# A change to a kernel

A Trainium2 kernel in Tile. Each change is traced through the code before it is run; then its result is given, and at the end why.

## The inputs

From the reference program:

~~~python
D_MODEL = 2048
BATCH = 1
SEQ = 512
DEPTH = 1
PLE_DIM = 256
HEAD_DIM = 128
ATTN_HEADS = 8
RET_HEADS = 8
ATTN_WIDTH = ATTN_HEADS * HEAD_DIM
RET_WIDTH = RET_HEADS * HEAD_DIM
MIX_WIDTH = ATTN_WIDTH + RET_WIDTH
IN_COLS = 3 * ATTN_WIDTH + 4 * RET_WIDTH
D_FF = -(-(8 * D_MODEL) // (3 * 256)) * 256
MOBA_BLOCK = 256
MOBA_TOPK = 3
MOBA_Q_CHUNK = 32
RET_CHUNK = 128
ROPE_THETA = 10000.0
RMS_EPS = 1e-6
NEG_INF = -1e30
kernel_name = "hymba_moba_retnet_hybrid_layer"
_drawn_inputs = setup_inputs
def setup_inputs(seed: int = 0) -> dict:
    key = jax.random.key(seed)
    ks = jax.random.split(key, 20)
    f32 = jnp.float32
    nrm = lambda k, shape, fan: jax.random.normal(k, shape, f32) * (fan ** -0.5)
    gain = lambda k, shape: 1.0 + 0.05 * jax.random.normal(k, shape, f32)
    return {
        "x": jax.random.normal(ks[0], (BATCH, SEQ, D_MODEL), f32),
        "p": jax.random.normal(ks[1], (DEPTH, BATCH, SEQ, PLE_DIM), f32),
        "g_mix": gain(ks[2], (DEPTH, D_MODEL)),
        "w_in": nrm(ks[3], (DEPTH, D_MODEL, IN_COLS), D_MODEL),
        "q_norm": gain(ks[4], (DEPTH, HEAD_DIM)),
        "k_norm": gain(ks[5], (DEPTH, HEAD_DIM)),
        "g_ret": gain(ks[6], (DEPTH, RET_WIDTH)),
        "w_o": nrm(ks[7], (DEPTH, MIX_WIDTH, D_MODEL), MIX_WIDTH),
        "g_ffn": gain(ks[8], (DEPTH, D_MODEL)),
        "w_gate": nrm(ks[9], (DEPTH, D_MODEL, D_FF), D_MODEL),
        "w_up": nrm(ks[10], (DEPTH, D_MODEL, D_FF), D_MODEL),
        "w_down": nrm(ks[11], (DEPTH, D_FF, D_MODEL), D_FF),
        "g_ple": gain(ks[12], (DEPTH, D_MODEL)),
        "w_ple_gate": nrm(ks[13], (DEPTH, D_MODEL, D_MODEL), D_MODEL),
        "b_ple_gate": 0.01 * jax.random.normal(ks[14], (DEPTH, D_MODEL), f32),
        "w_ple_proj": nrm(ks[15], (DEPTH, PLE_DIM, D_MODEL), PLE_DIM),
    }
def setup_inputs(seed=0):
    import zlib
    import numpy as np
    out = dict(_drawn_inputs(seed))
    spreads = {}
    factors = {'q_norm': 8.0, 'k_norm': 8.0, 'g_ret': 2.746, 'g_ple': 23.881, 'b_ple_gate': 200.0}
    for name, (base, spread) in spreads.items():
        noise = np.random.default_rng([zlib.crc32(name.encode()), seed]).standard_normal(out[name].shape)
        drawn = base * np.exp(spread * noise) if base else spread * noise
        out[name] = __import__('jax').numpy.asarray(drawn.astype(out[name].dtype))
    for name, factor in factors.items():
        out[name] = (out[name] * factor).astype(out[name].dtype)
    return out
~~~

## The kernel

This version passes the check below. Parts that the changes do not touch are left out, as marked.

~~~python
import math
from contextlib import ExitStack
import numpy as np
import concourse.bass as bass
import concourse.tile as tile
from concourse import mybir
from concourse._compat import with_exitstack
F32 = mybir.dt.float32
F32R = mybir.dt.float32r
BF16 = mybir.dt.bfloat16
AF = mybir.ActivationFunctionType
ALU = mybir.AluOpType
AX = mybir.AxisListType
P = 128
T = 512
D = 2048
NB = T // P
NC = D // P
NS = D // 512
HD = 128
NPAIR = 4
DFF = 5632
FS = DFF // 512
EPS = 1e-6
NEG = -1e30
SCALE = 1.0 / math.sqrt(HD)
@with_exitstack
def layer_kernel(ctx, tc, x, xT, pT, g_mix, wqk, w_vg, qk_norm, g_ret, w_ow, g_ffn,
# ... lines 29 to 31 left out
    PSUM = bass.MemoryType.PSUM
    def pool(name, bufs=1, side="left", **kw):
        return tc.tile_pool(name=name, bufs=bufs, side=side, reuse_waits="tile", **kw)
    consts = ctx.enter_context(tc.tile_pool(name="consts", bufs=1))
    stat = ctx.enter_context(tc.tile_pool(name="stat", bufs=4))
    rawq = ctx.enter_context(tc.tile_pool(name="rawq", bufs=4))
    wq = ctx.enter_context(tc.tile_pool(name="wq", bufs=3))
    tp_p = ctx.enter_context(tc.tile_pool(name="tp_p", bufs=2, space=PSUM))
    dram = ctx.enter_context(tc.tile_pool(name="dram", bufs=1, space=bass.MemoryType.DRAM))
    def split(H, L, src, scale=None):
        if scale is None:
            nc.scalar.activation(H, src, AF.Copy)
            nc.vector.tensor_tensor(L, src, H.bitcast(F32), op=ALU.subtract)
        else:
            nc.scalar.activation(H, src, AF.Copy, scale=scale)
            nc.vector.scalar_tensor_tensor(L, src, scale, H.bitcast(F32),
                                           op0=ALU.mult, op1=ALU.subtract)
    in_order = [False]
    def matmul(*args, **kw):
        ins = nc.tensor.matmul(*args, **kw)
        if in_order[0]:
            tc.keep_in_program_order(ins)
    def transpose(o, a):
        ins = nc.tensor.transpose(o, a, ident)
        if in_order[0]:
            tc.keep_in_program_order(ins)
    def mm3(o, aH, aL, bH, bL, start, stop, goes_on=False):
        matmul(o, aH, bH, start=start, stop=False, skip_group_check=goes_on)
        matmul(o, aH, bL, start=False, stop=False, skip_group_check=goes_on)
        matmul(o, aL, bH, start=False, stop=stop, skip_group_check=goes_on)
    def sub(o, a, b):
        nc.vector.tensor_tensor(o, a, b, op=ALU.subtract)
    def plus(o, a, b):
        nc.vector.tensor_tensor(o, a, b, op=ALU.add)
    def power(dst, src, n):
        nc.gpsimd.tensor_tensor(dst, src, neghalf[:, :1].to_broadcast([P, n]), op=ALU.pow)
    def rstd_of(ssq, r):
        nc.vector.tensor_reduce(r, ssq, axis=AX.X, op=ALU.add)
        nc.vector.tensor_scalar(r, r, 1.0 / D, EPS, op0=ALU.mult, op1=ALU.add)
        power(r, r, NB)
    def over_partitions(r):
        tp = tp_p.tile([P, T], F32, name="tp", tag="tp")
        for b in range(NB):
            transpose(tp[:, b * P:(b + 1) * P], r[:, b:b + 1].to_broadcast([P, P]))
        return tp
    ident = consts.tile([P, P], F32)
    neghalf = consts.tile([P, 1], F32)
    gm = consts.tile([P, NC], F32)
    gf = consts.tile([P, NC], F32)
    gp = consts.tile([P, NC], F32)
    gr = consts.tile([P, 8], F32)
    nc.vector.memset(neghalf, -0.5)
    nc.scalar.dma_start(gm, g_mix)
    ssq = [stat.tile([P, NB, NS], F32, name=f"ssq{i}", bufs=1) for i in range(3)]
    rstd = [stat.tile([P, NB], F32, name=f"rstd{i}", bufs=1) for i in range(3)]
    ORDER = ["1", "5", "6", "3", "7", "2", "4"]
    def kept(name, n):
        return {p: dram.tile([P, n + 2 if p == "4" and n == 4 else n, 2, 256], F32R, name=f"{name}_{p}")
                for p in ORDER}
    KG = [8, 8, 6]
# ... lines 92 to 95 left out
    xd = [[dram.tile([P, NS, T], F32, name=f"x{i}_{b}") for b in range(NB)] for i in range(4)]
    ppd = [dram.tile([P, NS, T], F32, name=f"pp_{b}") for b in range(NB)]
    vd = [dram.tile([P, NB, 2, 1024], F32R, name=f"v_{i}") for i in range(2)]
    sgd = dram.tile([P, NB, 1024], F32, name="sg")
    BANK = {"1": "X", "5": "Z", "6": "Y", "3": "Z", "7": "Y", "2": "X", "4": "Y"}
    OPENS = "1564"
    SOURCE = {"1": "11", "5": "11", "6": "11", "3": "22", "7": "12", "2": "21", "4": "11"}
    QUARTER = {"3": (0, 1), "7": (1, 1), "2": (0, 0), "4": (1, 0)}
# ... lines 104 to 106 left out
    pools = {}
    def later(n, fn):
        due.setdefault(now[0] + n, []).append(fn)
    def run(before=lambda i: None):
        i = -3
        while i < len(steps) or due:
            now[0] = i
            before(i)
            for n, act in ((2, "extract"), (3, "add"), (0, "multiply")):
                if 0 <= i + n < len(steps):
                    g, p, u = steps[i + n]
                    getattr(g, act)(p, u)
            for fn in due.pop(i, []):
                fn()
            i += 1
        steps.clear()
    def ev_tile(tag, bufs=2, shape=(P, T), name=None, dt=F32):
        return pools["ev"].tile(list(shape), dt, name=name or tag, tag=tag, bufs=bufs)
    def factors(a0, a1, sink):
        lo, hi = slice(0, 256), slice(256, 512)
        t = [ev_tile("t", 2, (P, 2, 256)) for _ in range(2)]
        s1, s2, s3, s4 = t[0][:, 0], t[0][:, 1], t[1][:, 0], t[1][:, 1]
        made = {"1": a0[:, lo], "5": s1, "6": s2, "3": s4, "7": s3, "2": a1[:, lo], "4": a1[:, hi]}
        first = {"5": lambda: sub(s1, a0[:, hi], a1[:, hi]), "6": lambda: sub(s2, a0[:, lo], s1),
                 "3": lambda: sub(s4, a1[:, lo], s2), "7": lambda: sub(s3, a1[:, hi], s2)}
        for p in ORDER:
            if p in first:
                first[p]()
            H, L, end = sink(p)
            split(H, L, made[p])
            end()
    def into(tiles, k):
        return lambda p: (tiles[p][:, k, 0, :], tiles[p][:, k, 1, :], lambda: None)
    def spill(where, k, wait=1):
        def sink(p):
            o = ev_tile("o", 4, (P, 2, 256), dt=F32R)
            store = lambda: nc.sync.dma_start(where[p][:, k].bitcast(F32), o.bitcast(F32))
            return o[:, 0, :], o[:, 1, :], lambda: later(wait, store) if wait else store()
        return sink
    def factor_tile(p):
        return pools.get("s" + p, pools["s"]).tile(
            [P, 8, 2, 256], F32R, name="s" + p, tag="s" + p)
    def reload(tiles, where, n, wait={}):
        def go(p):
            tiles[p] = factor_tile(p)
            nc.sync.dma_start(tiles[p][:, :n].bitcast(F32), where[p][:, :n].bitcast(F32))
            if n == 4 and p == "4":
                nc.sync.dma_start(tiles[p][:, 6:].bitcast(F32), where[p][:, 4:].bitcast(F32))
        return lambda p: later(wait[p], lambda: go(p)) if p in wait else go(p)
    class Group:
        def __init__(self, src, units, tiles, evac, order=None, after=lambda p: None, ready=lambda p, u: None):
            self.src, self.units, self.tiles, self.evac = src, units, tiles, evac
            self.after, self.ready = after, ready
            self.raw, self.bank, self.w, self.next = {}, {}, {}, None
            self.left = {p: len(units) for p in ORDER}
            steps.extend((self, p, u) for p, u in
                         (order or [(p, u) for p in ORDER for u in range(len(units))]))
        def load(self, q, u):
            t = rawq.tile([P, 2, T], F32, name="raw", tag={"11": "l1", "12": "bd"}.get(q, "c"))
            nc.sync.dma_start(t, self.src(int(q[0]) - 1, int(q[1]) - 1, self.units[u]))
            self.raw[q, u] = t
        def load_next(self, q, u):
            if self.next is not None:
                n, m = len(self.units), len(self.next.units)
                for v in [u] + (list(range(n, m)) if u == n - 1 else []):
                    if v < m:
                        self.next.load(q, v)
        def add(self, p, u):
            r = lambda q: self.raw[q, u]
            if p == "5":
                plus(r("11"), r("11"), r("12"))
            elif p == "6":
                plus(r("11"), r("11"), r("22"))
            elif p == "7":
                plus(r("12"), r("12"), r("22"))
                self.load("21", u)
            elif p == "4":
                plus(r("11"), r("11"), r("21"))
                self.load_next("22", u)
        def extract(self, p, u):
            wh = wq.tile([P, 2, T], F32R, name="wh", tag="wh")
            wl = wq.tile([P, 2, T], F32R, name="wl", tag="wl")
            split(wh, wl, self.raw[SOURCE[p], u])
            self.w[p, u] = wh, wl
            if p == "4":
                self.load_next("11", u)
            elif p == "7":
                self.load_next("12", u)
            self.ready(p, u)
        def multiply(self, p, u):
# ... lines 197 to 199 left out
            if first:
                self.bank[k] = [pools.get("chain" + k, pools["chain"]).tile([P, T], F32, name=k + str(b), tag=k + str(b))
# ... lines 202 to 213 left out
    def chained(groups):
        for a, b in zip(groups, groups[1:]):
            a.next = b
        for q in ("11", "12", "22"):
            for u in range(len(groups[0].units)):
                groups[0].load(q, u)
    def evacuate(finish, ahead=None):
        def evac(g, p):
            X, Y, Z = (g.bank.get(k) for k in "XYZ")
            quarter = QUARTER.get(p)
            early = [ahead(*quarter, b) if quarter and ahead else None for b in range(2)]
            def go():
                if p == "1":
                    g.e1 = [ev_tile("e1") for _ in range(2)]
                elif p == "5":
                    g.e5 = [ev_tile("e5") for _ in range(2)]
                elif p == "6":
                    g.v = [ev_tile("v") for _ in range(2)]
                for b in range(2):
                    if p == "1":
                        nc.scalar.activation(g.e1[b], X[b], AF.Copy)
                    elif p == "5":
                        nc.scalar.activation(g.e5[b], Z[b], AF.Copy)
                    elif p == "6":
                        sub(g.v[b], Y[b], g.e1[b])
                    elif p == "3":
                        plus(g.v[b], Z[b], g.v[b])
                        finish(*quarter, b, g.v[b], early[b])
                    elif p == "7":
                        sub(g.e1[b], Y[b], g.e1[b])
                        plus(g.e5[b], g.e5[b], g.e1[b])
                        finish(*quarter, b, g.e5[b], early[b])
                    elif p == "2":
                        finish(*quarter, b, X[b], early[b])
                    elif p == "4":
                        sub(g.e1[b], Y[b], g.e1[b])
                        finish(*quarter, b, g.e1[b], early[b])
            later(1 if p == "5" else 2, go)
        return evac
    def chunk_of(get, k):
        tp = tp_p.tile([P, T], F32, name="tp", tag="tp")
        for b in range(NB):
            transpose(tp[:, b * P:(b + 1) * P], get(b)[:, k * P:(k + 1) * P])
        return tp
    def to_factors(get, k0, sink, gain=None):
        tps = [chunk_of(get, k) for k in (k0, k0 + 1)]
        a1 = ev_tile("A")
        if gain is None:
            nc.scalar.activation(a1, tps[1], AF.Copy)
            factors(tps[0], a1, sink)
        else:
            a0 = ev_tile("A")
            nc.scalar.activation(a0, tps[0], AF.Copy, scale=gain(k0))
            nc.scalar.activation(a1, tps[1], AF.Copy, scale=gain(k0 + 1))
            factors(a0, a1, sink)
    def residual(n, i, units, old, new, turn):
        outs = {}
        def ahead(th, nh, b):
            t = ev_tile("g", 4, name="xin")
            nc.sync.dma_start(t, old(2 * th + b, 2 * n + nh))
            return t
        def finish(th, nh, b, part, t):
            tb = 2 * th + b
            s = 2 * n + nh
            o = t if (th, nh) == (0, 0) else part
            plus(o, part, t)
            later(1, lambda: nc.sync.dma_start(new(tb, s), o))
            if turn is None:
                return
            j, gain, where, tiles = turn
            sq = ev_tile("A", name="sq")
            nc.scalar.activation(sq, o, AF.Square, accum_out=ssq[j][:, tb, s:s + 1])
            outs[tb, nh] = o
            if len([k for k in outs if k[1] == nh]) < NB:
                return
            for u in range(2):
# ... lines 290 to 294 left out
                wait = 1 + 2 * u if n == 0 else units - 2 + u if nh else 1 + u
                later(wait, lambda u=u, sink=sink: to_factors(
                    lambda b: outs[b, nh], 2 * u, sink, lambda c: gain[:, 4 * s + c:4 * s + c + 1]))
            if n == 1 and nh == 0:
# ... lines 299 to 304 left out
    h = hp.tile([P, NC, 2, T], F32R, name="h", tag="h")
# ... lines 306 to 315 left out
    pools["chain"] = chain_ctx.enter_context(pool("chain", space=PSUM))
    zeros = ev_tile("o", 4, name="zeros", dt=BF16)
    nc.vector.memset(zeros, 0.0)
    warm = ev_tile("v", name="warm")
    nc.scalar.activation(warm[:, :P], zeros[:, :P], AF.Copy)
    idle = tp_p.tile([P, T], F32, name="tp", tag="tp")
    for _ in range(10):
        nc.tensor.matmul(idle, zeros[:, :P], zeros, start=True, stop=True)
    class Plain:
        def __init__(self):
            self.raw, self.w = {}, {}
            steps.extend((self, "q", u) for u in range(NC // 2))
        def load(self, u):
            self.raw[u] = rawq.tile([P, 2, T], F32, name="raw", tag="l1" if u < 4 else "c")
            nc.sync.dma_start(self.raw[u], wqk[0, u])
        def add(self, p, u):
            pass
        def extract(self, p, u):
            self.w[u] = [wq.tile([P, 2, T], F32R, name=n, tag=n) for n in ("wh", "wl")]
            split(*self.w[u], self.raw[u])
        def multiply(self, p, u):
            if u == 0:
                self.acc = [pools["chain"].tile([P, T], F32, name=k, tag=k) for k in ("Y0", "Y1", "Z0", "Z1")]
            wh, wl = self.w.pop(u)
            for b in range(NB):
                at = slice(b * P, (b + 1) * P)
                for c in range(2):
                    k = 2 * u + c
                    mm3(self.acc[b], h[:, k, 0, at], h[:, k, 1, at], wh[:, c, :], wl[:, c, :], k == 0, k == NC - 1)
            if u == NC // 2 - 1:
                later(1, self.evac)
        def evac(self):
            for b in range(NB):
                t = ev_tile("o", 4, name="z0")
                nc.scalar.activation(t, self.acc[b], AF.Copy)
                nc.sync.dma_start(zd[b], t)
    zd = [dram.tile([P, T], F32, name=f"z_{b}") for b in range(NB)]
    first = Plain()
    def h_chunk(k, tag="o", bufs=4):
        t = ev_tile(tag, bufs, name="x")
        nc.sync.dma_start(t, xT[k * P:(k + 1) * P, :])
        nc.scalar.activation(t, t, AF.Copy, scale=gm[:, k:k + 1])
        return t
    def first_factors(k):
        a = [h_chunk(2 * k + c, ("e1", "e5")[c], 2) for c in range(2)]
        lo, hi = slice(0, 256), slice(256, 512)
        t = [ev_tile("v", name="t", shape=(P, 2, 256)) for _ in range(2)]
        s1, s2, s3, s4 = t[0][:, 0], t[0][:, 1], t[1][:, 0], t[1][:, 1]
        sub(s1, a[0][:, hi], a[1][:, hi])
        sub(s2, a[0][:, lo], s1)
        split(s_h["5"][:, k, 0, :], s_h["5"][:, k, 1, :], s1)
        split(s_h["6"][:, k, 0, :], s_h["6"][:, k, 1, :], s2)
        sub(s4, a[1][:, lo], s2)
        sub(s3, a[1][:, hi], s2)
        split(s_h["3"][:, k, 0, :], s_h["3"][:, k, 1, :], s4)
        split(s_h["7"][:, k, 0, :], s_h["7"][:, k, 1, :], s3)
    def values(i):
        def finish(th, nh, b, part, _):
            tb = 2 * th + b
            H = ev_tile("o", 4, name="vH", dt=F32R)
            L = ev_tile("o", 4, name="vL", dt=F32R)
            split(H, L, part, rstd[0][:, tb:tb + 1])
            for k, t in enumerate((H, L)):
                later(1, lambda k=k, t=t: nc.sync.dma_start(
                    vd[i][:, tb, k, nh * T:(nh + 1) * T].bitcast(F32), t.bitcast(F32)))
        return evacuate(finish)
    def gates():
        def finish(th, nh, b, part, _):
            tb = 2 * th + b
            s = ev_tile("o", 4, name="sg") if (th, nh) == (0, 0) else part
            nc.scalar.activation(s, part, AF.Silu, scale=rstd[0][:, tb:tb + 1])
            later(1, lambda: nc.sync.dma_start(sgd[:, tb, nh * T:(nh + 1) * T], s))
        return evacuate(finish)
    kinds = [values(0), values(1), gates()]
# ... lines 390 to 392 left out
    nc.sync.dma_start(gf, g_ffn)
    nc.sync.dma_start(gp, g_ple)
    nc.sync.dma_start(gr, g_ret)
    def beside(i):
        if -2 <= i < NC // 2 - 2:
            for k in (2 * i + 4, 2 * i + 5):
                t = h_chunk(k)
                split(h[:, k, 0, :], h[:, k, 1, :], t)
            first.load(i + 2)
        if 4 <= i < 4 + NC // 2:
            first_factors(i - 4)
        for at, q in ((3, "11"), (6, "12"), (8, "22")):
            if at <= i < at + 4:
                groups[0].load(q, i - at)
        if 7 <= i < 23:
            b, s = divmod(i - 7, NS)
            t = ev_tile("o", 4, name="xn")
            nc.sync.dma_start(t, x[b * P:(b + 1) * P, s * T:(s + 1) * T])
            sq = ev_tile("o", 4, name="sq")
            nc.scalar.activation(sq, t, AF.Square, accum_out=ssq[0][:, b, s:s + 1])
        elif i == 23:
            rstd_of(ssq[0], rstd[0])
    run(beside)
    s_ctx.close()
    ev_ctx.close()
    chain_ctx.close()
    mix_ctx = ctx.enter_context(ExitStack())
    ap = mix_ctx.enter_context(pool("ap", side="right"))
    pools["ev"] = ev2 = mix_ctx.enter_context(pool("ev_mix", side="right"))
    acc_ctx = ctx.enter_context(ExitStack())
# ... lines 423 to 426 left out
    slot = [0]
    pieces = {}
    def at_slot(n, fn):
        pieces.setdefault(slot[0] + n, []).append(fn)
    def tick():
        slot[0] += 1
        for fn in pieces.pop(slot[0], []):
            fn()
    def rp_tile(name, shape=(P, T)):
        return ev2.tile(list(shape), F32, name=name, tag="rp", bufs=4)
    def rm_tile(name, shape=(P, T), dt=F32):
        return ev2.tile(list(shape), dt, name=name, tag="rm", bufs=4)
    hT = [(h[:, k, 0, :], h[:, k, 1, :]) for k in range(NC)]
    tags = ["l1", "bd", "c"]
    stream = [wqk[i, u] for i in range(1, 2 * NPAIR) for u in range(NC // 2)] + [pT] + [w_pp[n] for n in range(NS)]
    ready = []
    def weights():
        while stream and len(ready) < (3 if len(stream) > NS - 1 else 2):
            tags.append(tags.pop(0))
            raw = rawq.tile([P, 2, T], F32, name="raw", tag=tags[0])
            wh = wq.tile([P, 2, T], F32R, name="wh", tag="wh")
            wl = wq.tile([P, 2, T], F32R, name="wl", tag="wl")
            nc.sync.dma_start(raw, stream.pop(0))
            split(wh, wl, raw)
            ready.append((wh, wl))
        return ready.pop(0)
    def projection(rows):
        accs = [acc_p.tile([P, T], F32, name="acc", tag="acc") for _ in range(4)]
        for u in range(NC // 2):
            wh, wl = weights()
            for f in range(4):
                tick()
                at = slice(f * P, (f + 1) * P)
                for c in range(2):
                    k = 2 * u + c
                    H, L = hT[k]
                    if rows:
                        mm3(accs[f], H[:, at], L[:, at], wh[:, c, :], wl[:, c, :], k == 0, k == NC - 1)
                    else:
                        mm3(accs[f], wh[:, c, at], wl[:, c, at], H, L, k == 0, k == NC - 1)
        return accs
    sides = ap.tile([P, 3, P], F32, name="sides", tag="dec")
    mask, gain = sides[:, 0, :], sides[:, 1:, :]
    nc.sync.dma_start(mask, mask_c)
    nc.sync.dma_start(gain, bass.AP(tensor=qk_norm.tensor, offset=qk_norm.offset,
                                    ap=[[0, P], [HD, 2], [1, HD]]))
    nc.vector.tensor_scalar(gain[:, 0, :], gain[:, 0, :], SCALE, None, op0=ALU.mult)
    tab = []
    tabs = [ap.tile([P, 2, NB, HD], F32, name="rope", tag=tag) for tag in ("rope", "rope2")]
    cs, sn = rm_tile("cs", (P, NB, HD)), rm_tile("sn", (P, NB, HD))
    nc.sync.dma_start(cs, rope_c[:, 0])
    nc.sync.dma_start(sn, rope_c[:, 1])
    for s in range(2):
        nc.vector.tensor_tensor(tabs[0][:, s], cs, gain[:, s:s + 1, :].to_broadcast([P, NB, HD]), op=ALU.mult)
        for u in range(2):
            here, there = slice(u * 64, u * 64 + 64), slice(64 - u * 64, 128 - u * 64)
            nc.vector.tensor_tensor(tabs[1][:, s, :, here], sn[:, :, here],
                                    gain[:, s:s + 1, there].to_broadcast([P, NB, 64]), op=ALU.mult)
    rstd1 = rstd[0]
    rstd1sq = stat.tile([P, NB], F32, name="rstd1sq", bufs=1)
    nc.vector.tensor_tensor(rstd1sq, rstd1, rstd1, op=ALU.mult)
    def load_ropeT():
        t = ap.tile([P, 2, T], F32, name="ropeT", tag="rope")
        nc.sync.dma_start(t, ropeT_c)
        bc = rp_tile("bc")
        nc.scalar.activation(bc, over_partitions(rstd1), AF.Copy)
        nc.vector.tensor_tensor(t, t, bc[:, None, :].to_broadcast([P, 2, T]), op=ALU.mult)
        tab.append(t)
    def qk_pair():
        H = ap.tile([P, T], F32R, name="qkH", tag="qkH", bufs=4)
        L = ap.tile([P, T], F32R, name="qkL", tag="qkL", bufs=4)
        return H, L
    def v_of(i):
        v = ap.tile([P, NB, 2, 256], F32R, name="v", tag="v")
        j = i % NPAIR
        for b in range(NB):
            nc.sync.dma_start(v[:, b].bitcast(F32), vd[i // NPAIR][:, b, :, j * 256:(j + 1) * 256].bitcast(F32))
        return v
    def p_tiles():
        PH = ap.tile([P, 1664], F32R, name="PH", tag="PH")
        PL = ap.tile([P, 1664], F32R, name="PL", tag="PL")
        return PH, PL
    def weighted(v, ps, j):
        PH, PL = ps
        hd = slice(j * HD, (j + 1) * HD)
        o = at_p.tile([P, T], F32, name="at", tag="at")
        for kb in range(NB):
            q0 = min(kb, 2) * P
            at = slice(384 * kb + q0, 384 * kb + T)
            mm3(o[:, q0:], v[:, kb, 0, hd], v[:, kb, 1, hd], PH[:, at], PL[:, at], kb == 0, kb == NB - 1)
        return o
    def qk_attn(i):
        made, norms = [], []
        def evac(b, acc):
            z = rp_tile("z", (P, 2, 2, HD))
            m = rm_tile("m", (P, 2, 2, 2, HD // 2))
            a4 = acc.rearrange("p (s h d) -> p s h d", s=2, h=2)
            a5 = acc.rearrange("p (s h u e) -> p s h u e", s=2, h=2, u=2)
            cs, sn = tabs
            nc.vector.tensor_tensor(z, a4, cs[:, :, b, None, :].to_broadcast([P, 2, 2, HD]), op=ALU.mult)
            half = HD // 2
            for u in range(2):
                nc.vector.tensor_tensor(m[:, :, :, u], a5[:, :, :, 1 - u],
                                        sn[:, :, b, None, u * half:(u + 1) * half].to_broadcast([P, 2, 2, half]),
                                        op=ALU.mult)
            ms = stat.tile([P, 4], F32, name="ms")
            sq = rm_tile("sq")
            for j in range(4):
                nc.scalar.activation(sq[:, j * HD:(j + 1) * HD], acc[:, j * HD:(j + 1) * HD],
                                     AF.Square, accum_out=ms[:, j:j + 1])
            nc.vector.tensor_scalar(ms, ms, rstd1sq[:, b:b + 1], 1.0 / HD, op0=ALU.mult, op1=ALU.mult)
            nc.vector.tensor_scalar(ms, ms, EPS, None, op0=ALU.add)
            rs = stat.tile([P, 4], F32, name="rs", tag="rsqk", bufs=2 * NB)
            power(rs, ms, 4)
            nc.vector.tensor_scalar(rs, rs, rstd1[:, b:b + 1], None, op0=ALU.mult)
            plus(z, z, m.rearrange("p s h u e -> p s h (u e)"))
            z3 = z.rearrange("p s h d -> p (s h) d")
            for j in (2, 3):
                nc.scalar.activation(z3[:, j], z3[:, j], AF.Copy, scale=rs[:, j:j + 1])
            made.append(z)
            norms.append(rs)
        if i == 0:
            for b in range(NB):
                t = rm_tile("z0")
                nc.sync.dma_start(t, zd[b])
                evac(b, t)
        else:
            for b, acc in enumerate(projection(True)):
                evac(b, acc)
        return made, norms
    def attend(z, norms, v, j):
        got, pts, ps = [], {}, []
        def turned(s):
            tp = tp_p.tile([P, T], F32, name="tp", tag="tp")
            for b in range(NB):
                transpose(tp[:, b * P:(b + 1) * P], z[b][:, s, j, :])
            H, L = qk_pair()
            split(H, L, tp)
            got.extend([H, L])
        def scores(qb):
            qH, qL, kH, kL = got
            nk = (qb + 1) * P
            q = slice(qb * P, nk)
            n = max(nk, 256)
            s = at_p.tile([P, T], F32, name="at", tag="at")
            mm3(s[:, :n], qH[:, q], qL[:, q], kH[:, :n], kL[:, :n], True, True)
            nc.vector.tensor_tensor(s[:, q], s[:, q], mask, op=ALU.add)
            mx = stat.tile([P, 1], F32, name="mx")
            nc.vector.tensor_reduce(mx, s[:, :nk], axis=AX.X, op=ALU.max, negate=True)
            scale = norms[qb][:, j:j + 1]
            nc.vector.tensor_scalar(mx, mx, scale, None, op0=ALU.mult)
            pt = ap.tile([P, T], F32, name="pt", tag="pt", bufs=2)
            sm = stat.tile([P, 1], F32, name="sm")
            nc.scalar.activation(pt[:, :nk], s[:, :nk], AF.Exp, bias=mx, scale=scale, accum_out=sm)
            nc.vector.reciprocal(sm, sm)
            nc.vector.tensor_scalar(pt[:, :nk], pt[:, :nk], sm, None, op0=ALU.mult)
            pts[qb] = pt
        def weights_turned(qb):
            if not ps:
                ps.extend(p_tiles())
                for t in ps:
                    nc.vector.tensor_scalar(t[:, 1408:1536], ident, 0.0, None, op0=ALU.mult)
            PH, PL = ps
            nk = (qb + 1) * P
            tp = tp_p.tile([P, T], F32, name="tp", tag="tp")
            for kb in range(qb + 1):
                transpose(tp[:, kb * P:(kb + 1) * P], pts[qb][:, kb * P:(kb + 1) * P])
            blocks = lambda t: t.rearrange("p (k c) -> p k c", c=P)[:, qb:4 * qb + 1:3, :]
            split(blocks(PH), blocks(PL), tp[:, :nk].rearrange("p (k c) -> p k c", c=P))
        def result():
            o = weighted(v[0], ps, j)
            a = ev_tile("A", name="o")
            nc.scalar.activation(a, o, AF.Copy)
            return a
        return turned, scores, weights_turned, result
    def qk_ret(i):
        made = []
        def evac(f, acc):
            if f == 2:
                both = ap.tile([P, 2, T], F32, name="zr", tag="rope2")
                z, m = both[:, 0], both[:, 1]
            else:
                z, m = rm_tile("zr"), rm_tile("mr")
            nc.scalar.activation(z, acc, AF.Copy)
            half = HD // 2
            nc.scalar.dma_start(m[:half], z[half:])
            nc.scalar.dma_start(m[half:], z[:half])
            cs, sn = tab[0][:, 0, :], tab[0][:, 1, :]
            nc.vector.tensor_tensor(z, z, cs, op=ALU.mult)
            nc.vector.tensor_tensor(m, m, sn, op=ALU.mult)
            nc.vector.tensor_tensor(z, z, m, op=ALU.add)
            H, L = qk_pair()
            split(H, L, z)
            made.append((H, L))
        for f, acc in enumerate(projection(False)):
            evac(f, acc)
        return made
    def retain(qk, v, j, h):
        (qH, qL), (kH, kL) = qk[j], qk[2 + j]
        own = {}
        def load():
            own["dec"] = ap.tile([P, P + T], F32, name="dec", tag="dec")
            nc.sync.dma_start(own["dec"], decay_c[h])
            own["sg"] = rp_tile("sg", (P, NB, HD))
            nc.sync.dma_start(own["sg"], sgd[:, :, h * HD:(h + 1) * HD])
        def scores(kb):
            if kb == 0:
                own["p"] = p_tiles()
            PH, PL = own["p"]
            q0 = min(kb, 2) * P
            n = T - q0
            d0 = P - (kb * P - q0)
            s = at_p.tile([P, T], F32, name="at", tag="at")
            k = slice(kb * P, (kb + 1) * P)
            mm3(s[:, :n], kH[:, k], kL[:, k], qH[:, q0:], qL[:, q0:], True, True)
            pf = ap.tile([P, T], F32, name="pt", tag="pt", bufs=2)
            nc.vector.tensor_tensor(pf[:, :n], s[:, :n], own["dec"][:, d0:d0 + n], op=ALU.mult)
            at = slice(384 * kb + q0, 384 * kb + T)
            split(PH[:, at], PL[:, at], pf[:, :n])
        def normed(half):
            PH, PL = own["p"]
            if half == 0:
                own["r"] = rp_tile("r", (P, NB, HD))
                own["ms"] = stat.tile([P, NB], F32, name="ms")
                own["sq"] = ap.tile([P, T], F32, name="pt", tag="pt", bufs=2)
            r, ms, sq = own["r"], own["ms"], own["sq"]
            hd = slice(j * HD, (j + 1) * HD)
            o = at_p.tile([P, 2, 2, HD], F32, name="at", tag="at")
            for qb in (2 * half, 2 * half + 1):
                for kb in range(qb + 1):
                    at = slice(384 * kb + qb * P, 384 * kb + (qb + 1) * P)
                    matmul(o[:, qb % 2], PH[:, at], v[0][:, kb, :, hd], start=kb == 0, stop=False)
                    matmul(o[:, qb % 2], PL[:, at], v[0][:, kb, :, hd], start=False, stop=kb == qb)
            both = slice(2 * half, 2 * half + 2)
            nc.scalar.activation(r[:, both], o[:, :, 0], AF.Copy)
            plus(r[:, both], r[:, both], o[:, :, 1])
            for qb in (2 * half, 2 * half + 1):
                nc.scalar.activation(sq[:, qb * P:(qb + 1) * P], r[:, qb], AF.Square, accum_out=ms[:, qb:qb + 1])
            if half == 0:
                return
            nc.vector.tensor_scalar(ms, ms, 1.0 / HD, EPS, op0=ALU.mult, op1=ALU.add)
            rs = stat.tile([P, NB], F32, name="rs")
            power(rs, ms, NB)
            for qb in range(NB):
                nc.vector.scalar_tensor_tensor(r[:, qb], r[:, qb], rs[:, qb:qb + 1], own["sg"][:, qb],
                                               op0=ALU.mult, op1=ALU.mult)
        def result():
            tp = tp_p.tile([P, T], F32, name="tp", tag="tp")
            for qb in range(NB):
                transpose(tp[:, qb * P:(qb + 1) * P], own["r"][:, qb])
            a = ev_tile("A", name="r")
            nc.scalar.activation(a, tp, AF.Copy, scale=gr[:, h:h + 1])
            return a
        return load, scores, normed, result
    def back(p, pairs):
        return nc.sync.dma_start(s_o[p][:, pairs].bitcast(F32), s_mix[p][:, pairs].bitcast(F32))
    def paced(ins, by):
        tc.add_manual_dep(ins.ins, by.ins.name, mybir.DependencyInfo(mybir.DependencyClass.Sync, mybir.DependencyReason.DATA),
                          reason="paced")
    s_o = {}
    def mixed(i, made):
        spilled = spill(s_mix, i, 0)
        direct = into(s_o, i)
        factors(*made, lambda p: (direct if p in s_o else spilled)(p))
    def heads(i, made):
        out, v, plan = [], [], []
        def put(fn, *at):
            plan.extend((n, lambda k=k: fn(k)) for k, n in enumerate(at))
        at_slot(8, lambda: v.append(v_of(i)))
        if i < NPAIR:
            for j, (turns, steps_s, steps_w, last) in enumerate(((11, (14, 15, 18, 19), (18, 19, 22, 23), 26),
                                                                 (20, (24, 25, 28, 29), (28, 29, 32, 33), 38))):
                turned, scores, weights_turned, result = attend(*made, v, j)
                put(turned, turns, turns + 1)
                put(weights_turned, *steps_w)
                put(scores, *steps_s)
                plan.append((last, lambda result=result: out.append(result())))
            if i == 0:
                plan = [(n + 3, fn) for n, fn in plan]
        else:
            for j, (at, steps_s, steps_n, last) in enumerate(((8, (11, 12, 13, 14), (17, 18), 24),
                                                              (16, (19, 20, 21, 22), (25, 26), 31))):
                load, scores, normed, result = retain(made, v, j, 2 * (i - NPAIR) + j)
                plan.append((at, load))
                put(scores, *steps_s)
                put(normed, *steps_n)
                plan.append((last, lambda result=result: out.append(result())))
        for n, fn in plan:
            at_slot(n, fn)
        at_slot(plan[-1][0], lambda: mixed(i, out))
    for i in range(2 * NPAIR):
        if i == NPAIR:
            load_ropeT()
        qk = qk_attn(i) if i < NPAIR else qk_ret(i)
        heads(i, qk)
    h_ctx.close()
    pools["s"] = ctx.enter_context(pool("s2"))
    s_o.update({p: factor_tile(p) for p in "1563"})
    pTH, pTL = weights()
    for n in range(NS):
        wh, wl = weights()
        accs = [acc_p.tile([P, T], F32, name="acc", tag="acc") for _ in range(NB)]
        for b in range(NB):
            tick()
            at = slice(b * P, (b + 1) * P)
            for c in range(2):
                mm3(accs[b], pTH[:, c, at], pTL[:, c, at], wh[:, c, :], wl[:, c, :], c == 0, c == 1)
            t = (rm_tile if n else rp_tile)("pp")
            copied = nc.scalar.activation(t, accs[b], AF.Copy)
            nc.sync.dma_start(ppd[b][:, n], t)
        for p in "156":
            paced(back(p, slice(2 * n, 2 * n + 2 if n < 3 else 7)), copied)
    paced(back("3", slice(0, 7)), copied)
    acc_ctx.close()
    pools["chain"] = ctx.enter_context(pool("chain2", space=PSUM))
    def take_over(i):
        if 0 <= i < 8:
            tick()
            tick()
        if i == 5:
            at_ctx.close()
            pools["chainY"] = ctx.enter_context(pool("chain3", space=PSUM, side="right"))
        if i == 8:
            assert not pieces
            in_order[0] = False
            mix_ctx.close()
            later_s = ctx.enter_context(pool("s3"))
            pools.update({"s" + p: later_s for p in "724"})
            pools["ev"] = ctx.enter_context(pool("ev3", side="right"))
            s_o.update({p: factor_tile(p) for p in "724"})
            for p in "724":
                nc.sync.dma_start(s_o[p].bitcast(F32), s_mix[p].bitcast(F32))
    s_c, s_e = {}, {}
    s_d = [{}, {}, {}]
    turning = {"1": 4, "5": 1}
    groups = []
    for n in range(2):
        groups.append(Group(lambda kh, nh, u, n=n: w_ow[n, kh, nh, u], range(4), s_o,
                            residual(n, 0, 4, lambda tb, s: x[tb * P:(tb + 1) * P, s * T:(s + 1) * T],
                                     lambda tb, s: xd[0][tb][:, s], (1, gf, s_h2, s_c)),
                            None if n else in_units(((0, 1, 2), (3,))),
                            reload(s_c, s_h2, 4, turning) if n else lambda p: None))
    def swiglu(j):
        kg = min(j // 4, 2)
        act = {}
        def finish(th, nh, b, part, _):
# ... lines 773 to 776 left out
            r = rstd[1][:, tb:tb + 1]
            s = ev_tile("g", 4) if th == 0 else part
            nc.scalar.activation(s, part, AF.Silu, scale=r)
            a = act[tb]
            nc.vector.scalar_tensor_tensor(a, a, r, s, op0=ALU.mult, op1=ALU.mult)
            if tb == 3:
                for u in range(2):
                    sink = spill(s_a[kg], 2 * (j - 4 * kg) + u)
                    later(1 + 2 * u, lambda u=u, sink=sink: to_factors(lambda b: act[b], 2 * u, sink))
        return evacuate(finish)
    for j in range(FS):
        groups.append(Group(lambda kh, nh, u, j=j: w_gu[j, kh, nh, u], range(4), s_c, swiglu(j),
                            None if j else in_units(((0, 1), (3,), (2,))),
                            reload(s_d[0], s_a[0], KG[0]) if j == FS - 1 else lambda p: None))
    first = [0, 4, 8, 11]
    for kg in range(3):
        for n in range(2):
            after = lambda p: None
            if n == 1:
                after = reload(s_d[kg + 1], s_a[kg + 1], KG[kg + 1]) if kg < 2 else reload(s_e, s_h3, 4, turning)
            groups.append(Group(lambda kh, nh, u, n=n: w_dn[n, kh, nh, u], range(first[kg], first[kg + 1]), s_d[kg],
                                residual(n, kg, first[kg + 1] - first[kg], lambda tb, s, kg=kg: xd[kg][tb][:, s],
                                         lambda tb, s, kg=kg: xd[kg + 1][tb][:, s],
                                         (2, gp, s_h3, s_e) if kg == 2 else None), None, after))
    bias_t = []
    def load_bias():
        for s in range(NS):
            t = ev_tile("o", 4, name="bias")
            nc.sync.dma_start(t, bass.AP(tensor=b_pg.tensor, offset=b_pg.offset + s * T, ap=[[0, P], [1, T]]))
            bias_t.append(t)
    def gate(n):
        def ahead(th, nh, b):
            tb, s = 2 * th + b, 2 * n + nh
            t = [ev_tile("g", 4, name="xin"), ev_tile("g", 4, name="pp")]
            nc.sync.dma_start(t[0], xd[3][tb][:, s])
            nc.sync.dma_start(t[1], ppd[tb][:, s])
            return t
        def finish(th, nh, b, part, t):
            tb, s = 2 * th + b, 2 * n + nh
            o = ev_tile("A", name="y") if (th, nh) == (0, 0) else part
            nc.vector.scalar_tensor_tensor(o, part, rstd[2][:, tb:tb + 1], bias_t[s], op0=ALU.mult, op1=ALU.add)
            nc.scalar.activation(o, o, AF.Sigmoid)
            nc.vector.tensor_tensor(o, o, t[1], op=ALU.mult)
            plus(o, o, t[0])
            nc.sync.dma_start(out[tb * P:(tb + 1) * P, s * T:(s + 1) * T], o)
        return evacuate(finish, ahead)
    for n in range(2):
        groups.append(Group(lambda kh, nh, u, n=n: w_pl[n, kh, nh, u], range(4), s_e, gate(n),
                            None if n else in_units(((0, 1), (3,), (2,)))))
    chained(groups)
    b_at = steps.index((groups[-2], "3", 0))
    def before(i):
        take_over(i)
        if i == b_at:
            load_bias()
    run(before)
def _constants():
    pos = np.arange(T, dtype=np.float32)
    inv_a = np.power(np.float32(10000.0), -np.arange(0, HD, 2, dtype=np.float32) / np.float32(HD))
    inv_r = np.power(np.float32(10000.0), -np.linspace(0.0, 1.0, HD // 2, dtype=np.float32))
    rope = []
    for inv in (inv_a, inv_r):
# ... lines 839 to 850 left out
def _units(w):
    K, N = w.shape
    return np.ascontiguousarray(w.reshape(K // 256, 2, P, N // 512, 512).transpose(3, 0, 2, 1, 4))
def _quarters(w):
    K, N = w.shape
    return np.ascontiguousarray(w.reshape(K // 512, 2, 2, P, N // 1024, 2, 512).transpose(4, 2, 5, 0, 3, 1, 6))
def _layout(x, p, g_mix, w_in, q_norm, k_norm, g_ret, w_o, g_ffn, w_gate, w_up,
            w_down, g_ple, w_ple_gate, b_ple_gate, w_ple_proj):
    c = np.ascontiguousarray
    W = w_in[0]
# ... lines 861 to 876 left out
def kernel(**inputs):
# ... lines 878 to 882 left out
    for name, a in arrays.items():
        feeds[f"in_{name}"] = a
        args[name] = nc.dram_tensor(f"in_{name}", a.shape, mybir.dt.from_np(a.dtype), kind="ExternalInput").ap()
    o = nc.dram_tensor("out_0", (T, D), F32, kind="ExternalOutput").ap()
# ... lines 887 to 891 left out
~~~

## The check

Each version is built for the chip and then run in the instruction-level simulator with its race detector on. The run must end, and the outputs must be finite and agree with the reference within bounds. A version can fail by a data race, a semaphore race, a deadlock, NaN or inf, wrong values, a read of memory that it has not written, or a refusal by the build. The simulator fills memory that was never written with NaN and refuses most reads of bytes that still belong to an earlier tile. Tile gives a tile its slot at its first write; tiles of one tag take their slots in the order in which the code first writes them, while other ready work may be reordered; a deadlock over slots is found when the kernel is built.

## Change 1, to the kernel above

~~~diff
--- before.py
+++ after.py
@@ -349,7 +349,13 @@
                 t = ev_tile("o", 4, name="z0")
                 nc.scalar.activation(t, self.acc[b], AF.Copy)
                 nc.sync.dma_start(zd[b], t)
+                squares(ms0[b], ev_tile("v", name="sq"), self.acc[b])
     zd = [dram.tile([P, T], F32, name=f"z_{b}") for b in range(NB)]
+    ms0 = [stat.tile([P, 4], F32, name="ms0", bufs=NB) for _ in range(NB)]
+    def squares(ms, junk, of):
+        for j in range(4):
+            nc.scalar.activation(junk[:, j * HD:(j + 1) * HD], of[:, j * HD:(j + 1) * HD],
+                                 AF.Square, accum_out=ms[:, j:j + 1])
     first = Plain()
     def h_chunk(k, tag="o", bufs=4):
         t = ev_tile(tag, bufs, name="x")
@@ -399,18 +405,18 @@
                 t = h_chunk(k)
                 split(h[:, k, 0, :], h[:, k, 1, :], t)
             first.load(i + 2)
-        if 4 <= i < 4 + NC // 2:
-            first_factors(i - 4)
-        for at, q in ((3, "11"), (6, "12"), (8, "22")):
+        if 5 <= i < 5 + NC // 2:
+            first_factors(i - 5)
+        for at, q in ((3, "11"), (7, "12"), (11, "22")):
             if at <= i < at + 4:
                 groups[0].load(q, i - at)
-        if 7 <= i < 23:
-            b, s = divmod(i - 7, NS)
+        if 9 <= i < 25:
+            b, s = divmod(i - 9, NS)
             t = ev_tile("o", 4, name="xn")
             nc.sync.dma_start(t, x[b * P:(b + 1) * P, s * T:(s + 1) * T])
             sq = ev_tile("o", 4, name="sq")
             nc.scalar.activation(sq, t, AF.Square, accum_out=ssq[0][:, b, s:s + 1])
-        elif i == 23:
+        elif i == 25:
             rstd_of(ssq[0], rstd[0])
     run(beside)
     s_ctx.close()
@@ -473,7 +479,10 @@
     nc.vector.tensor_scalar(gain[:, 0, :], gain[:, 0, :], SCALE, None, op0=ALU.mult)
     tab = []
     tabs = [ap.tile([P, 2, NB, HD], F32, name="rope", tag=tag) for tag in ("rope", "rope2")]
-    cs, sn = rm_tile("cs", (P, NB, HD)), rm_tile("sn", (P, NB, HD))
+    cs, sn = (ap.tile([P, NB, HD], F32, name=n, tag="pt", bufs=2) for n in ("cs", "sn"))
+    z0 = ap.tile([P, NB, 2, 256], F32R, name="z0", tag="v")
+    for b in range(NB):
+        nc.sync.dma_start(z0[:, b].rearrange("p c e -> p (c e)").bitcast(F32), zd[b])
     nc.sync.dma_start(cs, rope_c[:, 0])
     nc.sync.dma_start(sn, rope_c[:, 1])
     for s in range(2):
@@ -485,6 +494,9 @@
     rstd1 = rstd[0]
     rstd1sq = stat.tile([P, NB], F32, name="rstd1sq", bufs=1)
     nc.vector.tensor_tensor(rstd1sq, rstd1, rstd1, op=ALU.mult)
+    eps1 = stat.tile([P, NB], F32, name="eps1", bufs=1)
+    nc.vector.reciprocal(eps1, rstd1sq)
+    nc.vector.tensor_scalar(eps1, eps1, EPS, None, op0=ALU.mult)
     def load_ropeT():
         t = ap.tile([P, 2, T], F32, name="ropeT", tag="rope")
         nc.sync.dma_start(t, ropeT_c)
@@ -517,7 +529,7 @@
         return o
     def qk_attn(i):
         made, norms = [], []
-        def evac(b, acc):
+        def evac(b, acc, ms=None):
             z = rp_tile("z", (P, 2, 2, HD))
             m = rm_tile("m", (P, 2, 2, 2, HD // 2))
             a4 = acc.rearrange("p (s h d) -> p s h d", s=2, h=2)
@@ -529,17 +541,13 @@
                 nc.vector.tensor_tensor(m[:, :, :, u], a5[:, :, :, 1 - u],
                                         sn[:, :, b, None, u * half:(u + 1) * half].to_broadcast([P, 2, 2, half]),
                                         op=ALU.mult)
-            ms = stat.tile([P, 4], F32, name="ms")
-            sq = rm_tile("sq")
-            for j in range(4):
-                nc.scalar.activation(sq[:, j * HD:(j + 1) * HD], acc[:, j * HD:(j + 1) * HD],
-                                     AF.Square, accum_out=ms[:, j:j + 1])
-            nc.vector.tensor_scalar(ms, ms, rstd1sq[:, b:b + 1], 1.0 / HD, op0=ALU.mult, op1=ALU.mult)
-            nc.vector.tensor_scalar(ms, ms, EPS, None, op0=ALU.add)
+            if ms is None:
+                ms = stat.tile([P, 4], F32, name="ms")
+                squares(ms, rm_tile("sq"), acc)
+            plus(z, z, m.rearrange("p s h u e -> p s h (u e)"))
+            nc.vector.tensor_scalar(ms, ms, 1.0 / HD, eps1[:, b:b + 1], op0=ALU.mult, op1=ALU.add)
             rs = stat.tile([P, 4], F32, name="rs", tag="rsqk", bufs=2 * NB)
             power(rs, ms, 4)
-            nc.vector.tensor_scalar(rs, rs, rstd1[:, b:b + 1], None, op0=ALU.mult)
-            plus(z, z, m.rearrange("p s h u e -> p s h (u e)"))
             z3 = z.rearrange("p s h d -> p (s h) d")
             for j in (2, 3):
                 nc.scalar.activation(z3[:, j], z3[:, j], AF.Copy, scale=rs[:, j:j + 1])
@@ -547,9 +555,7 @@
             norms.append(rs)
         if i == 0:
             for b in range(NB):
-                t = rm_tile("z0")
-                nc.sync.dma_start(t, zd[b])
-                evac(b, t)
+                evac(b, z0[:, b].rearrange("p c e -> p (c e)").bitcast(F32), ms0[b])
         else:
             for b, acc in enumerate(projection(True)):
                 evac(b, acc)
@@ -606,7 +612,7 @@
                 both = ap.tile([P, 2, T], F32, name="zr", tag="rope2")
                 z, m = both[:, 0], both[:, 1]
             else:
-                z, m = rm_tile("zr"), rm_tile("mr")
+                z, m = [(rp_tile if f == 3 else rm_tile)(n) for n in ("zr", "mr")]
             nc.scalar.activation(z, acc, AF.Copy)
             half = HD // 2
             nc.scalar.dma_start(m[:half], z[half:])
@@ -687,15 +693,16 @@
     def mixed(i, made):
         spilled = spill(s_mix, i, 0)
         direct = into(s_o, i)
+        assert (not s_o) == (i < 2 * NPAIR - 2)
         factors(*made, lambda p: (direct if p in s_o else spilled)(p))
     def heads(i, made):
         out, v, plan = [], [], []
         def put(fn, *at):
             plan.extend((n, lambda k=k: fn(k)) for k, n in enumerate(at))
-        at_slot(8, lambda: v.append(v_of(i)))
+        at_slot(17 if i <= NPAIR else 8, lambda: v.append(v_of(i)))
         if i < NPAIR:
-            for j, (turns, steps_s, steps_w, last) in enumerate(((11, (14, 15, 18, 19), (18, 19, 22, 23), 26),
-                                                                 (20, (24, 25, 28, 29), (28, 29, 32, 33), 38))):
+            for j, (turns, steps_s, steps_w, last) in enumerate(((12, (15, 16, 19, 20), (19, 20, 23, 24), 27),
+                                                                 (21, (25, 26, 39, 40), (29, 30, 42, 43), 46))):
                 turned, scores, weights_turned, result = attend(*made, v, j)
                 put(turned, turns, turns + 1)
                 put(weights_turned, *steps_w)
@@ -705,15 +712,17 @@
                 plan = [(n + 3, fn) for n, fn in plan]
         else:
             for j, (at, steps_s, steps_n, last) in enumerate(((8, (11, 12, 13, 14), (17, 18), 24),
-                                                              (16, (19, 20, 21, 22), (25, 26), 31))):
+                                                              (18, (19, 20, 21, 22), (25, 26), 31))):
                 load, scores, normed, result = retain(made, v, j, 2 * (i - NPAIR) + j)
-                plan.append((at, load))
                 put(scores, *steps_s)
                 put(normed, *steps_n)
+                plan.append((at, load))
                 plan.append((last, lambda result=result: out.append(result())))
+            if i == NPAIR:
+                plan = [(n + 6, fn) for n, fn in plan]
         for n, fn in plan:
             at_slot(n, fn)
-        at_slot(plan[-1][0], lambda: mixed(i, out))
+        at_slot(plan[-1][0] + (2 if i < NPAIR else 9 if i < 2 * NPAIR - 1 else 0), lambda: mixed(i, out))
     for i in range(2 * NPAIR):
         if i == NPAIR:
             load_ropeT()
@@ -731,12 +740,15 @@
             at = slice(b * P, (b + 1) * P)
             for c in range(2):
                 mm3(accs[b], pTH[:, c, at], pTL[:, c, at], wh[:, c, :], wl[:, c, :], c == 0, c == 1)
-            t = (rm_tile if n else rp_tile)("pp")
+            if n:
+                t = rm_tile("pp")
+            else:
+                t = rp_tile("pp") if b > 1 else ap.tile([P, T], F32, name="pp", tag="pt", bufs=2)
             copied = nc.scalar.activation(t, accs[b], AF.Copy)
-            nc.sync.dma_start(ppd[b][:, n], t)
-        for p in "156":
-            paced(back(p, slice(2 * n, 2 * n + 2 if n < 3 else 7)), copied)
-    paced(back("3", slice(0, 7)), copied)
+            nc.gpsimd.dma_start(ppd[b][:, n], t)
+        for p in "156" if n < 3 else ():
+            paced(back(p, slice(2 * n, 2 * n + 2)), copied)
+    paced(back("3", slice(0, 6)), copied)
     acc_ctx.close()
     pools["chain"] = ctx.enter_context(pool("chain2", space=PSUM))
     def take_over(i):
~~~

### Trace

1. The diff in order.
 - `Plain.evac`: `squares` reads each `self.acc[b]` again on ScalarE. Junk goes to tag "v", sums to `ms0[b]`.
 - `beside`: first_factors moves to i=5..12, "12" loads to 7..10, "22" loads to 11..14, x squares to 9..24, `rstd_of` to 25.
 - Setup: `cs`, `sn` take tag "pt" and `z0` takes tag "v". `eps1` is new.
 - `qk_attn.evac`: new epsilon formula, with `ms` passed in for i=0.
 - `qk_ret`: f=3 uses tag "rp".
 - `mixed`, `heads`: an assert and new slot numbers.
 - pp stage: two tiles in "pt", stores on gpsimd, `back` covers pairs 0..5 only.

2. Who writes `ms0` before `evac(b, ..., ms0[b])`? `squares` writes columns 0..3 through `accum_out=ms[:, j:j + 1]`, and all four b are covered. The tag has bufs=NB for four tiles, so none waits for another. `squares` is defined before `run(beside)` calls it. ScalarE may read PSUM, and Tile orders the reuse of Y and Z after those reads.

3. Could tag "v" (2 bufs) lock in the first phase? Plain's last multiply is i=7, so its evac runs at i=8. The four "sq" tiles, which nothing reads, release after their own writes, and first_factors' pairs after local reads. `g.v` comes later, at the evacuation of "6".

4. Could `g.e1` take both "e1" slots before the last first_factors? The construction of these groups is not printed. With the default order, "1" occupies steps 8..11 and `go` runs at 13, while first_factors(7) is at 12. `s_h["5"]` unit 3 is multiplied at step 15, after k=7 at 12. Closed for that order.

5. Raw loads: the add of "5" unit 0 is at i=9 and its "12" load at 7. The add of "6" unit 0 is at i=13 and its "22" load at 11; unit 3 is 16 against 14. In tag "c", Plain's units 4..7 are split by i=5. Under an unprinted different order these margins could shrink; the printed lines do not decide that.

6. Is `rstd[0]` ready for `values`? The squares at i=9..24 make 16 tiles, b=0,s=0 to b=3,s=3. "3" ends at step 23, and `later(2)` gives i=25. `before(i)` calls `rstd_of` before `due.pop(25)`. The write is traced first.

7. Formula: old `(ms*r²/HD+EPS)^-0.5 * r` equals `(ms/HD + EPS/r²)^-0.5`. `eps1` is the reciprocal of `rstd1sq` times EPS, then a [P,1] scalar. The values agree and stay finite.

8. `z0` is [P,4,2,256], 8192 bytes as in `v_of`, filled from `zd[b]` through an F32 bitcast and read as F32 of width 512. `cs` and `sn` are 2048 bytes each, the size of "pt". Both are consumed by the tabs before the first `scores`.

9. Slots: projection(i) ticks 32 times, so heads(i) starts at 32i. Mixed runs at 51, 80, 112, 144, 174, 200, 232, 255. The `s_o` update follows slot 224, so i=5 sees it empty and i=6, 7 do not. The assert holds. The last slot, 255, is within the 256 ticks before `assert not pieces`.

10. Tag "v" has one slot. heads(0) j=1 reads it at 49, and `v_of(1)` is also slot 49. Is the order wrong? heads(0) appended first, so the result precedes the reload. Middle: v(3) is read until 142, v(4) written at 145. Last: v(6) is read at 218, v(7) written at 232.

11. "PH"/"PL": j=1 of i=0 is read at 49, and the next allocation is 51. For i=3 it is 142 against retain(4)'s 145. The shifted retain(4) ends at 160 against 171. "pt": at slots 19 and 20 `weights_turned` is listed before `scores`, so the old tile is read first. j=1 uses 25, 26 then 29, 30 then 39, 40 then 42, 43, and the next i starts at 47.

12. "qkH" has four slots. At 128, f=2 and f=3 of qk_ret(4) find two still held by heads(3) j=1, whose last scores are at slot 136, inside projection(5). Can projection(5) get its accumulators? Each is released by `nc.scalar.activation(z, acc, AF.Copy)`, which needs "rope2" for f=2 and "rp" for f=3, not a qk slot. "rope2" is free after evac(3), and z(3) is last read at 118. PE therefore reaches slot 136, and the first scores of retain(4) are at 145. No cycle.

13. "rp" around 160: r1 lives 159..165, and zr and mr join it, three of four. Earlier, zr, mr, sg0 and r0 fill four, with sg1 at 152; by then slot 136 lets zr and mr go. "dec": the mask is read until 136, dec(4) written at 142, and j=1's load at 152 follows the scores at 148.

14. "A": mixed(4) is at 174 and the next first result at 184; 200 against 216; 232 against 248. Norms: two sets of four in eight slots, and set 0 ends before set 2.

15. Pair 6: mixed(6) at 232 writes `s_o` "1563"[:,6] directly and spills "724" to `s_mix`, which `take_over(8)` loads whole. Pairs 0..5 come from `back`, and mixed(5) at 200 precedes it. Pair 7 is written at 255. No hole and no doubled write.

16. pp stores: `nc.gpsimd.dma_start` is a plain F32 SBUF-to-DRAM copy, legal on SWDGE. The Trainium skill's page on DMA puts SWDGE rings in an SBUF carveout, which its page on SBUF gives as 16 KiB per partition. Is that carveout present? First phase in bytes: rawq 12*4096=49152, wq 6*4096=24576, h 65536, s_h four factor tiles 65536 (taking factor_tile's shape), ev tags e1, e5, v 12288 and o 8192, together 225280. The limit is 229376, leaving 4096. With 32-byte padding, consts take about 768 and stat about 1088 plus the new 160, so about 2080 remain. The passing code thus exceeds 208 KiB, so the carveout appears smaller than usual. Its size is set among unprinted lines of `kernel`, and whether 128 rows of 2048 bytes still fit is not decided by what is printed.

17. Pool closings: at_p is last used at 250 and closed after tick 252. `z`/`m` at f=3 keep their shape.

18. Weighing: every tag closes with a consistent margin, and no certain fault was found. The riskiest new access is the delayed read of v, closed by the append order at slot 49; the riskiest dependence is the qk wait, closed by the accumulator copy needing no qk slot. The residual doubt is the SWDGE store against a reduced carveout, a possible build refusal. The forecast is a pass.

Verdict before the run: it passes the check (chance of passing: 68 in 100).

### Result

The version passed the check.

## Why change 1 passed

A near version deadlocked:

~~~text
DeadlockException: Deadlock detected!
Tile raw_1052 (needed by I-1053, InstDMACopy from kernel.py::166) is waiting for a slot of tag 'bd' of pool 'rawq' (bufs=4); all of that tag's slots are held by raw_527, raw_577, raw_629, raw_680.
Tile raw_1237 (needed by I-1238, InstDMACopy from kernel.py::166) is waiting for a slot of tag 'l1' of pool 'rawq' (bufs=4); all of that tag's slots are held by raw_363, raw_405, raw_447, raw_477.
Tile x_846 (needed by I-847, InstDMACopy from kernel.py::362) is waiting for a slot of tag 'e1' of pool 'ev' (bufs=2); all of that tag's slots are held by e1_842, e1_843.
[cut]
~~~

From that version to this one:

~~~diff
--- before.py
+++ after.py
@@ -350,5 +350,5 @@
                 nc.scalar.activation(t, self.acc[b], AF.Copy)
                 nc.sync.dma_start(zd[b], t)
-                later(1 + b // 2, lambda b=b, t=t: squares(ms0[b], t, self.acc[b]))
+                squares(ms0[b], ev_tile("v", name="sq"), self.acc[b])
     zd = [dram.tile([P, T], F32, name=f"z_{b}") for b in range(NB)]
     ms0 = [stat.tile([P, 4], F32, name="ms0", bufs=NB) for _ in range(NB)]
@@ -406,6 +406,6 @@
                 split(h[:, k, 0, :], h[:, k, 1, :], t)
             first.load(i + 2)
-        if 7 <= i < 7 + NC // 2:
-            first_factors(i - 7)
+        if 5 <= i < 5 + NC // 2:
+            first_factors(i - 5)
         for at, q in ((3, "11"), (7, "12"), (11, "22")):
             if at <= i < at + 4:
@@ -694,4 +694,5 @@
         spilled = spill(s_mix, i, 0)
         direct = into(s_o, i)
+        assert (not s_o) == (i < 2 * NPAIR - 2)
         factors(*made, lambda p: (direct if p in s_o else spilled)(p))
     def heads(i, made):
@@ -746,7 +747,7 @@
             copied = nc.scalar.activation(t, accs[b], AF.Copy)
             nc.gpsimd.dma_start(ppd[b][:, n], t)
-        for p in "156":
-            paced(back(p, slice(2 * n, 2 * n + 2 if n < 3 else 7)), copied)
-    paced(back("3", slice(0, 7)), copied)
+        for p in "156" if n < 3 else ():
+            paced(back(p, slice(2 * n, 2 * n + 2)), copied)
+    paced(back("3", slice(0, 6)), copied)
     acc_ctx.close()
     pools["chain"] = ctx.enter_context(pool("chain2", space=PSUM))
~~~

The place most easily broken is tag "e1" of pool "ev", with two slots. `h_chunk(2 * k + c, ("e1", "e5")[c], 2)` takes one per call. The evacuation of product "1" then takes both through `g.e1 = [ev_tile("e1") for _ in range(2)]` and keeps them through "4".

With Plain on steps 0 to 7 and the default order, "1" fills steps 8 to 11, and `later(... 2, go)` runs at the end of i=13. Here `if 5 <= i < 5 + NC // 2` puts the last `first_factors` at i=12, so its "e1" request precedes both.

The near version ran `first_factors(i - 7)` up to i=14. Its message shows x_846 waiting for "e1", held by e1_842 and e1_843. The close numbering fits `go` at i=13 followed by `first_factors(7)` at i=14. That call fills the k=7 chunks of factors "5", "6", "3" and "7". The held tiles cannot be released until the evacuations of "6", "7" and "4" have used them, and products "6" and "7" need those chunks: a cycle. The raw_1052 and raw_1237 waits are likely consequences, since the message is cut.

The rule comes from the code and the message: same-tag tiles take slots in written order, so a long-lived pair that takes all of its tag's slots must come after the last short-lived user that feeds it.

The trace in hindsight. Step 4 decided it: it asked whether `g.e1` could take both "e1" slots before the last `first_factors`, and closed it with 13 against 12. The near version's message names exactly that tag. Recounted figures hold, among them mixed at 51 to 255 and 225280 bytes. Step 4 rested on group construction that is left out, as did the margins of step 5; the message's tile numbers support the default order. Step 16 took the factor tile shape and guessed a smaller carveout; the pass shows that the build fits and accepts the store, while ring capacity on a chip stays not run. Step 18 ranked the v read as riskiest, though "e1" had only one iteration of margin.

To carry over. When a change delays a producer that borrows slots of a tag, compute the iteration of its last request and that of the first long-lived holder of the same tag, and, if the holder comes first and takes all of the tag's slots, check that its release does not need that producer's output.
